# A change to a kernel

A Trainium2 kernel in Tile. Each change is traced through the code before it is run; then its result is given, and at the end why.

## The inputs

From the reference program:

~~~python
D_MODEL = 1024
BATCH = 1
SEQ = 1024
DEPTH = 2
GRID_W = 64
CTX_LEN = 256
N_EVEN = (DEPTH + 1) // 2
N_ODD = DEPTH // 2
LRU_W = D_MODEL // 2
LRU_HEADS = 8
LRU_HD = LRU_W // LRU_HEADS
LRU_C = 8.0
CONV_W = 4
CONV_LEFT = 2
FFT_W = D_MODEL - LRU_W
FFT_GROUPS = 8
FFT_GD = FFT_W // FFT_GROUPS
AB_IN = 2 * LRU_W + FFT_W
NA_HEADS = 16
NA_HD = D_MODEL // NA_HEADS
NA_KH = 8
NA_KW = 16
FFN_HIDDEN = -(-8 * D_MODEL // (3 * 256)) * 256
EPS = 1e-6
kernel_name = 'hybrid_rglru_fnet_natten_dit_block'
_drawn_inputs = setup_inputs
def setup_inputs(seed: int = 0) -> dict:
    key = jax.random.key(seed)
    ks = jax.random.split(key, 25)
    D, F = D_MODEL, FFN_HIDDEN
    u = jax.random.uniform(ks[20], (N_EVEN, 2, LRU_W), jnp.float32, minval=0.9, maxval=0.999)
    a0 = u ** (1.0 / LRU_C)
    return {
        'x': _normal(ks[0], (BATCH, SEQ, D), 1.0),
        'c': _normal(ks[1], (BATCH, D), 1.0),
        'ctx': _normal(ks[2], (BATCH, CTX_LEN, D), 1.0),
        'c_ctx': _normal(ks[3], (D,), 1.0),
        'w_mod': _normal(ks[4], (DEPTH, D, 6 * D), 0.5 * D ** -0.5),
        'b_mod': _normal(ks[5], (DEPTH, 6 * D), 0.02),
        'g_pre_mix': 1.0 + _normal(ks[6], (DEPTH, D), 0.02),
        'g_post_mix': 1.0 + _normal(ks[7], (DEPTH, D), 0.02),
        'g_pre_ffn': 1.0 + _normal(ks[8], (DEPTH, D), 0.02),
        'g_post_ffn': 1.0 + _normal(ks[9], (DEPTH, D), 0.02),
        'w_ffn_gate': _normal(ks[10], (DEPTH, D, F), D ** -0.5),
        'w_ffn_up': _normal(ks[11], (DEPTH, D, F), D ** -0.5),
        'w_ffn_down': _normal(ks[12], (DEPTH, F, D), F ** -0.5),
        'w_in_ab': _normal(ks[13], (N_EVEN, D, AB_IN), D ** -0.5),
        'conv_w': _normal(ks[14], (N_EVEN, CONV_W, LRU_W), CONV_W ** -0.5),
        'conv_b': _normal(ks[15], (N_EVEN, LRU_W), 0.02),
        'lru_w_a': _normal(ks[16], (N_EVEN, 2, LRU_HEADS, LRU_HD, LRU_HD), LRU_HD ** -0.5),
        'lru_b_a': _normal(ks[17], (N_EVEN, 2, LRU_W), 0.02),
        'lru_w_i': _normal(ks[18], (N_EVEN, 2, LRU_HEADS, LRU_HD, LRU_HD), LRU_HD ** -0.5),
        'lru_b_i': _normal(ks[19], (N_EVEN, 2, LRU_W), 0.02),
        'lru_lam': jnp.log(a0) - jnp.log1p(-a0),
        'w_out_ab': _normal(ks[21], (N_EVEN, LRU_W + FFT_W, D), (LRU_W + FFT_W) ** -0.5),
        'w_qkv_na': _normal(ks[22], (N_ODD, D, 3 * D), D ** -0.5),
        'rpb_na': _normal(ks[23], (N_ODD, NA_HEADS, 2 * NA_KH - 1, 2 * NA_KW - 1), 0.1),
        'w_out_na': _normal(ks[24], (N_ODD, D, D), D ** -0.5),
    }
def setup_inputs(seed=0):
    import zlib
    import numpy as np
    out = dict(_drawn_inputs(seed))
    spreads = {}
    factors = {'g_pre_mix': 6.827,
     'g_post_mix': 6.564,
     'g_pre_ffn': 5.192,
     'g_post_ffn': 7.08,
     'lru_b_a': 8.0,
     'lru_b_i': 8.0,
     'rpb_na': 8.0}
    for name, (base, spread) in spreads.items():
        noise = np.random.default_rng([zlib.crc32(name.encode()), seed]).standard_normal(out[name].shape)
        drawn = base * np.exp(spread * noise) if base else spread * noise
        out[name] = __import__('jax').numpy.asarray(drawn.astype(out[name].dtype))
    for name, factor in factors.items():
        out[name] = (out[name] * factor).astype(out[name].dtype)
    return out
~~~

## The kernel

This version passes the check below. Parts that the changes do not touch are left out, as marked.

~~~python
from contextlib import ExitStack
import numpy as np
import concourse.bass as bass
import concourse.tile as tile
from concourse import mybir
F32 = mybir.dt.float32
F32R = mybir.dt.float32r
BF16 = mybir.dt.bfloat16
AF = mybir.ActivationFunctionType
ALU = mybir.AluOpType
PSUM = bass.MemoryType.PSUM
DRAM = bass.MemoryType.DRAM
P = 128
D = 1024
T = 1024
L = 256
TT = T + L
KD = D // P
NF = 22
HEADS = 16
EPS = 1e-6
NEG = -1e30
SEQ = 'C1o N1o S0 D4 R0e R0o T2e H2e L2e T2o H2o L2o E0e E0o C0e N0e V3 A3'
PREP = 1
# ... lines 25 to 31 stand in the diff
DUS = (1, 2, 2, 1)
DU = 1
# ... lines 34 to 39 stand in the diff
MD = (2, 2)
NS = 10
NX = 4
DWD = 6
DX = (4, 1, 1)
KD1 = 2
KM = 0
DM = 0
PB = 1
# ... lines 49 to 51 left out
TS = 26
SBUF0, SBUF1 = 1, 2
BLOCKS = ((0, 1, 2, 3), (4, 5, 6, 7))
CTX = (-2, -1)
class Ahead:
    def __init__(self, loads, depth, ready=None):
        self.loads, self.depth, self.ready, self.got, self.at, self.done = list(loads), depth, ready, [], 0, 0
    def take(self):
        self.at += 1
        return self[self.at - 1]
    def __getitem__(self, i):
        if self.ready is None:
            self.load(i + self.depth + 1)
        else:
            self.load(i + 1)
            self.finish(i + self.ready + 1)
            self.load(i + self.depth + 1)
        return self.got[i]
    def load(self, n):
        while len(self.got) < min(n, len(self.loads)):
            self.got.append(self.loads[len(self.got)]())
    def run(self, n):
        for i in range(self.at, self.at + n):
            self[i]
        self.finish()
    def finish(self, n=None):
        n = len(self.got) if n is None else min(n, len(self.got))
        while self.done < n:
# ... lines 80 to 90 stand in the diff
        ps = kern.t(kern.pp, [P, 512], F32, "g")
        for q, x in enumerate(xs):
            kern.nc.tensor.transpose(ps[:, q * P:(q + 1) * P], x[:, k * P:(k + 1) * P], kern.ident)
        return ps
    def vectors(self, k):
        return self.kern.G[self.l][self.i][:, 0, k:k + 1], self.kern.mt[self.l][:, 3 * self.i, 0, k:k + 1]
    def modulated(self, ps, k, *dsts):
        scale, bias = self.vectors(k)
        for dst in dsts:
            self.kern.nc.scalar.activation(dst, ps, AF.Identity, bias=bias, scale=scale)
    def first(self, rows):
        for k in range(4):
            self.first_of(rows, k)
    def first_of(self, rows, k):
        kern = self.kern
        nc = kern.nc
        xs = [rows[m] for m in range(4)]
        r = kern.row()
# ... lines 109 to 111 left out
        scale, bias = self.vectors(k)
        u = self.unit("B11", k)
        nc.scalar.activation(c11, ps, AF.Copy, scale=scale)
        self.modulated(ps, k, u[:, 0])
        nc.vector.scalar_tensor_tensor(u[:, 1], c11, bias, u[:, 0].bitcast(F32), op0=ALU.add, op1=ALU.subtract)
        self.modulated(self.turned(xs, k + 4), k + 4, b21)
        u = self.unit("B21", k)
        kern.split(b21, u[:, 0], u[:, 1], "dve")
    def second(self, rows):
        kern = self.kern
        xs = [rows[m] for m in range(4, 8)]
        dve, pool = kern.nc.vector.tensor_tensor, kern.nc.gpsimd.tensor_tensor
        sub = ALU.subtract
        for k in range(4):
            r = self.row()
            b12, b22 = r[:, :512], r[:, 512:]
            u = self.unit("B22", k)
            self.modulated(self.turned(xs, k + 4), k + 4, b22, u[:, 0])
            dve(u[:, 1], b22, u[:, 0].bitcast(F32), op=sub)
            ps = self.turned(xs, k)
            self.modulated(ps, k, b12)
            c11, b21 = self.kept[k]
            r1, r2, r3, r4 = (kern.t(kern.yp, [P, 512], F32, "y", bufs=kern.ny) for _ in range(4))
            kern.nc.vector.scalar_tensor_tensor(r1, ps, self.vectors(k)[0], c11, op0=ALU.mult, op1=sub)
            pool(r3, b22, b12, op=sub)
            dve(r2, b22, r1, op=sub)
            pool(r4, b21, r2, op=sub)
            for n, r, e in (("T1", r1, dve), ("T2", r2, dve), ("T3", r3, pool), ("T4", r4, dve)):
                u = self.unit(n, k)
                kern.nc.scalar.activation(u[:, 0], r, AF.Copy)
                e(u[:, 1], r, u[:, 0].bitcast(F32), op=sub)
class Weights:
    def __init__(self, kern, l, cx):
        self.kern, self.l, self.at, self.extra = kern, l, 0 if cx else 512, None
    def tile(self, tag, n, dt=F32R):
        return self.kern.t(self.kern.uw, [P, 2, n], dt, tag)
    def load(self, f):
        kern = self.kern
        self.f = f
        pool = self.extra if f % 2 and self.extra else kern.uw
        self.raw = [kern.t(pool if n in EX else kern.uw, [P, 1024], F32, n) for n in ("rg", "ru")]
        for i in range(2):
            kern.nc.sync.dma_start(out=self.raw[i], in_=kern.a["w_gu"][self.l, f, i])
    def sums(self):
        rg, ru = self.raw
# ... lines 157 to 159 left out
        pool(rs[3], rg[:, h1], ru[:, h1], op=ALU.subtract)
        pool(rs[1], ru[:, h1], ru[:, h2], op=ALU.add)
        pool(rs[2], rs[1], rg[:, h1], op=ALU.subtract)
        pool(rs[4], rg[:, h2], rs[2], op=ALU.subtract)
    def gate(self):
        u = self.tile("ga", 1024)
        self.kern.split(self.raw[0], u[:, 0], u[:, 1])
        self.ga = u
# ... lines 168 to 172 left out
    def up(self):
        u, b = self.tile("up", 1024), self.at
# ... lines 175 to 177 left out
class Pairs(Weights):
    def load(self, j):
        kern = self.kern
        self.raw = [kern.t(kern.uw, [P, 1024], F32, n) for n in ("rg", "ru")]
        for i in range(2):
            kern.nc.sync.dma_start(out=self.raw[i], in_=kern.a["w_qk"][8 * i + j])
class PostNorm:
    def __init__(self, kern, ms, gains, src, store, fast=False):
        self.kern, self.ms, self.gains, self.src, self.put, self.fast = kern, ms, gains, src, store, fast
        self.ys, self.sss, self.xs = {}, {}, {}
    def load(self, tiles):
        for i in tiles:
            m = self.ms[i]
            x = self.xs[i] = self.kern.xrow(m)
            self.kern.nc.sync.dma_start(out=x, in_=self.src(m))
    def done(self, i, half, c, y=None):
        kern = self.kern
# ... lines 195 to 206 left out
        st = kern.t(kern.small, [P, 1], F32, "ss", bufs=8)
        nc.gpsimd.tensor_tensor(st, ss[:, 0:1], ss[:, 1:2], op=ALU.add)
        r = kern.rstd_of(st)
        x1, x2 = (x[:, 512 * h:512 * h + 512] for h in (1 - half, half))
# ... lines 211 to 213 left out
        add.tensor_tensor(x2, x2, y, op=ALU.add)
        self.put(m, x)
class Keep:
    def __init__(self, done):
        self.done = done
    def load(self, tiles):
        pass
class Kernel:
    def __init__(self, ctx, tc, a, out, dbg=None, stage=99):
        self.ctx, self.tc, self.nc, self.a, self.out = ctx, tc, tc.nc, a, out
        self.dbg = dbg or {}
        self.stage = stage
        self.uid = 0
        self.spl = []
    def pool(self, name, bufs=1, space=None, side=None, stack=None):
        kw = dict(name=name, bufs=bufs)
        if space is not None:
            kw["space"] = space
        if side is not None:
            kw["side"] = side
        if space is not DRAM:
            kw["reuse_waits"] = "tile"
        return (stack or self.ctx).enter_context(self.tc.tile_pool(**kw))
    def t(self, pool, shape, dt=F32, tag=None, bufs=None):
        self.uid += 1
        kw = {"name": f"{tag}_{self.uid}", "tag": tag}
        if bufs is not None:
            kw["bufs"] = bufs
        return pool.tile(list(shape), dt, **kw)
    def open_w(self):
        st = self.w_stack = ExitStack()
        self.wraw = self.pool("wraw", bufs=2, side="right", stack=st)
        self.wsp = self.pool("wsp", bufs=2, side="right", stack=st)
    def unit(self):
        return self.t(self.units, [P, 2, 512], F32R, "u")
    def raw(self):
        return self.t(self.raws, [P, 512], F32, "r")
    def row(self):
        return self.unit().bitcast(F32).rearrange("p q n -> p (q n)")
# ... lines 253 to 255 left out
    def split(self, src, hi, lo, eng="act"):
        nc = self.nc
        i = nc.scalar.activation(hi, src, AF.Copy) if eng == "act" else nc.vector.tensor_copy(hi, src)
        j = nc.vector.tensor_tensor(lo, src, hi.bitcast(F32), op=ALU.subtract)
        self.spl.append((i, j))
    def before(self, first, then):
        info = mybir.DependencyInfo(mybir.DependencyClass.NoSync, mybir.DependencyReason.DATA)
        self.tc.add_manual_dep(then.ins, first.ins.name, info, reason="issue order")
# ... lines 264 to 269 left out
    def wload(self, src, unit=None):
        raw = self.raw()
        self.nc.sync.dma_start(out=raw, in_=src)
        return lambda: self.halves(raw, unit)
    def halves(self, raw, unit=None):
# ... lines 275 to 292 left out
        self.mraw = self.pool("mraw", bufs=n, side="left", stack=self.mraw_stack)
    def setup(self):
        nc, a = self.nc, self.a
        self.t(self.pool("even", side="right"), [P, 8], F32, "even")
        cp = self.const = self.pool("const", side="left")
# ... lines 298 to 323 left out
        self.x2 = {m: self.t(self.dram, [P, D], F32, f"x2_{m}") for m in range(-2, 8)}
# ... lines 325 to 333 left out
        st = {}
# ... lines 335 to 347 left out
        st = {"acc": {}}
# ... lines 349 to 374 left out
    def mod_finish(self, l, g, ps, pp, tag):
        nc, a = self.nc, self.a
        bias = self.t(self.mraw, [P, 512], F32, "mraw")
        nc.sync.dma_start(out=bias, in_=a["bmod"][l, g])
        mr = self.t(self.modp, [P, 512], F32, f"mg{max(g, 1)}")
        nc.vector.tensor_tensor(mr, ps, bias, op=ALU.add)
# ... lines 381 to 383 left out
        src = tp.rearrange("p s (v kk r) -> p v kk s r", v=2, kk=2)
# ... lines 385 to 424 left out
    def mixer(self):
# ... lines 426 to 445 left out
        def unit(k, s):
            _, n, ms, w = segs[s]
            ps = self.t(tp, [P, 512], F32, "t")
            for i, m in enumerate(ms):
                nc.tensor.transpose(ps[:, i * P:(i + 1) * P], xt[m][:, k * P:(k + 1) * P], self.ident)
            u = hT[k, s]
            self.modulate_split(ps, 0, 0, k, ((0, n, w),), (hfp, "hf"), u[:, 0], u[:, 1])
        def quarter(q):
            st = {}
            def step(r):
# ... lines 456 to 459 left out
                for j in range(4):
                    k = 4 * r + j
                    raw = self.t(mrp, [P, 512], F32, "mraw")
                    src = a["w_mod"][0, k * P:(k + 1) * P, 0:2048].rearrange("p (v c) -> p v c", v=2)
# ... lines 464 to 466 left out
            def finish():
# ... lines 468 to 472 left out
                src = pt.rearrange("p (v i) (w r) -> p v i w r", v=2, w=2)
# ... lines 474 to 495 left out
        early = {i: [self.t(z0p, [P, 512], F32, "z", bufs=4) for _ in range(2)] for i in first}
# ... lines 497 to 623 left out
        def lru_unit(ct, d):
# ... lines 625 to 629 left out
            rg = self.t(lp, [P, TT], F32, "gt0")
# ... lines 631 to 680 left out
        mods = [f for g in (1, 2) for f in self.mod_steps(0, g, tp, "t")]
# ... lines 682 to 805 left out
    def tok_block(self, ntile, nk, act, post, mid=None, fillers=(), start=0, every=1, order=None, apart=0, then=None):
        us = Ahead([lambda k=k, half=half: act(k, half) for half in range(2) for k in range(nk)], self.du)
        def mm(ps, i, j, w):
            u = us[j][i // 4]
            c = slice(i % 4 * P, i % 4 * P + P)
            k = j % nk
            self.mm3(ps, (u[:, 0, c], u[:, 1, c]), (w[:, 0], w[:, 1]), k == 0, k == nk - 1)
        for half in range(2):
# ... lines 814 to 829 left out
            for n, i in enumerate(order or range(ntile)):
# ... lines 831 to 837 left out
                if then and half:
                    post.load(order[n + 2:n + 3])
                    if n in then:
                        then[n]()
    def out_proj0(self, store, mid_last, cxp, then):
# ... lines 843 to 845 left out
        def wload(bi, half, k):
            c = slice(512 * half, 512 * half + 512)
            if k < 4:
                return self.wload(a["w_out0"][k * P:(k + 1) * P, c])
            j = k - 4
            if bi and half:
                if j < 3:
                    last[j] = self.t(self.uw, [P, (1, 1, 2)[j], 2, 512], F32, ("rg", "ru", "ga")[j])
                r = last[min(j, 2)][:, j // 3]
            else:
                r = self.unit().bitcast(F32)
            ra, rb = r[:, 0], r[:, 1]
            nc.sync.dma_start(out=ra, in_=a["w_outf"][0, j * P:(j + 1) * P, c])
            nc.sync.dma_start(out=rb, in_=a["w_outf"][1, j * P:(j + 1) * P, c])
            nc.vector.scalar_tensor_tensor(ra, rb, self.fsgw[:, j:j + 1], ra, op0=ALU.mult, op1=ALU.add)
            return lambda: self.halves(ra, bi and half and (lambda: self.t(self.uw, [P, 2, 512], F32R, f"s{k - 3}")))
        self.ws = Ahead([lambda b=b, half=half, k=k: wload(b, half, k) for b in range(2) for half in range(2) for k in range(8)], DW, DS[0])
        for bi, ms in enumerate((BLOCKS[0], BLOCKS[1] + CTX)):
            units = {}
            def act(k, half):
                if k in units:
                    return units[k]
                y = self.y0[k]
                u = self.unit()
                src = y[:, L:TT].rearrange("p (r c) -> p c r", c=64)[:, 8 * ms[0]:8 * ms[0] + 32, :]
                dst = [u[:, q].rearrange("p (c r) -> p c r", r=16) for q in range(2)]
                self.split(src, dst[0], dst[1])
                units[k] = [u]
                if bi:
                    c = self.t(cxp, [P, 2, L], F32R, f"cx{k}")
                    self.split(y[:, :L], c[:, 0], c[:, 1])
                    units[k].append(c)
                return units[k]
            def src(m):
                return a["ctx"][(m + 2) * P:(m + 3) * P, :] if m < 0 else a["xcm"][m * P:(m + 1) * P, :]
            def mid():
                self.ws.finish()
                self.ystack.close()
                self.open_u()
                xc = self.t(self.uw, [P, 2, 1024], F32R, "up").bitcast(F32)
                self.xrow = lambda m: self.row() if m >= 0 else xc[:, m + 2]
                mid_last()
            post = PostNorm(self, ms, gg, src, store, FAST)
            self.tok_block(len(ms), 8, act, post, bi and mid or None, order=bi and (4, 5, 0, 1, 2, 3), apart=8, then=bi and then)
    def open_u(self):
        self.u_stack = ExitStack()
        self.uw = self.pool("uw", side="left", stack=self.u_stack)
        for n in "rg up s2 s3 s1 s4 ga ru".split():
            k = {"rg": 1024, "ru": 1024, "up": 2048, "ga": 2048}.get(n, 1024)
            self.t(self.uw, [P, k], F32, n)
    def open_main(self):
        st = self.main_stack = ExitStack()
        self.pp = self.pool("ps_main", bufs=4, space=PSUM, stack=st)
        self.u2 = ExitStack()
        self.units = self.pool("units", bufs=NU, side="right", stack=self.u2)
    def open_y(self, nx=0, side="left", ny=4):
        self.ny = ny
        st = self.y_stack = ExitStack()
        self.yp = self.pool("y", side=side, stack=st)
        if nx:
            xp = self.pool("x", bufs=nx, side=side, stack=st)
            self.xrow = lambda m: self.t(xp, [P, D], F32, "x")
        else:
            self.xrow = lambda m: self.row()
    def load_scale(self, ms, src):
        xs = {}
        for m in ms:
            x = xs[m] = self.row()
# ... lines 914 to 920 stand in the diff
        def turn(k):
# ... lines 922 to 928 stand in the diff
                + [lambda: load(CTX)] + [lambda k=k: turn(k) for k in range(KD)])
    def ffn_up(self, l, W, T, hd, cx=None, fillers=()):
        nc, pp = self.nc, self.pp
        st = ExitStack()
        tp = self.pool("ut", side="left", stack=st)
        if not cx:
            W.extra = self.pool("ux", side="left", stack=st)
        add, sub = ALU.add, ALU.subtract
        pool, dve = nc.gpsimd.tensor_tensor, nc.vector.tensor_tensor
# ... lines 938 to 945 left out
        def plain(w1, w2):
            ps = self.t(pp, [P, 512], F32, "d")
            for k in range(KD):
                u, at = W.u[w2 if k // 4 else w1]
                c = slice(at + k % 4 * P, at + k % 4 * P + P)
                self.mm3(ps[:, :L], (u[:, 0, c], u[:, 1, c]), (cx[k][:, 0], cx[k][:, 1]), k == 0, k == KD - 1)
            return ps[:, :L]
        late = lambda: None
        for f in range(NF):
            def keep(n, h, f=f):
                if cx:
# ... lines 957 to 960 left out
            more = f + 1 < NF
            if more:
                W.load(f + 1)
            p1 = self.t(tp, [P, 512], F32, "p1", bufs=PB if cx else 2)
            ha = self.t(tp, [P, 512], F32, "ha", bufs=PB if cx else 2)
            hb = self.t(tp, [P, 512], F32, "hb", bufs=1 if cx else 2)
            ua, ub = (self.t(tp, [P, 512], F32, n) for n in ("ua", "ub"))
            ps = prod("A11", "B11", "d")
            nc.scalar.activation(p1, ps, AF.Copy)
            ps = prod("A12", "B21", "d")
            dve(ha, ps, p1, op=add)
            late()
            nc.scalar.activation(ha, ha, AF.Silu)
            if cx:
                pg = plain("A11", "A12")
                hc = self.t(tp, [P, L], F32, "hc", bufs=2)
                nc.scalar.activation(hc, pg, AF.Silu)
# ... lines 978 to 982 left out
            p5 = prod("S1", "T1", "d")
            dve(ub, p5, ub, op=add)
# ... lines 985 to 988 left out
            dve(ua, ps, p1, op=add)
# ... lines 990 to 992 left out
            dve(hb, p5, ua, op=add)
            pool(hb, hb, ub, op=ALU.mult)
            if cx or f % 2:
# ... lines 996 to 1000 left out
            if not cx:
                if f % 2:
                    ha0, s3 = even
                    dve(s3, hb, s3, op=sub)
                    keep("S2", s3)
                    dve(ha0, s3, ha0, op=add)
# ... lines 1007 to 1009 left out
                def late(f=f, ha=ha, hb=hb, ub=ub, keep=keep):
                    if f % 2:
                        dve(ub, ha, s3, op=sub)
# ... lines 1013 to 1016 left out
            if cx:
                pu = plain("A21", "A22")
                dve(hc, pu, hc, op=ALU.mult)
                nc.sync.dma_start(out=hd[NF // 2 + f // 4][:, f % 4 * L:f % 4 * L + L], in_=hc)
            if more:
                W.up()
            if fillers:
                fillers.pop(0)()
        late()
# ... lines 1026 to 1036 stand in the diff
        h = Ahead([lambda b=b, i=i: load(b, i) for b in range(2) for i in range(NF // 2)], DH)
        hc = Ahead([lambda i=i: loadc(i) for i in range((NF + 3) // 4)], 1)
        for b, ms in enumerate(blocks):
            if b and between:
                between()
            def act(k, half, b=b, ms=ms):
                u = [self.unit()]
                with self.tc.issue_after(self.last[0].ins) if b + half + k == 0 else ExitStack():
                    self.split(h[NF // 2 * b + k // 2][:, k % 2], u[0][:, 0], u[0][:, 1])
                if len(ms) > 4:
                    u.append(self.unit())
# ... lines 1048 to 1054 stand in the diff
        wp = self.pool("wd", side="right", stack=st)
        up = self.pool("sp", bufs=NS, side="left", stack=st)
        cp = self.pool("c", side="left", stack=st)
        xp = self.pool("x", bufs=NX, side="left", stack=st)
        add, sub = ALU.add, ALU.subtract
        pool, dve = nc.gpsimd.tensor_tensor, nc.vector.tensor_tensor
        self.xrow = lambda m: self.t(xp, [P, D], F32, "x")
        unit, self.unit = self.unit, lambda: self.t(up, [P, 2, 512], F32R, "u")
        K = NF // 2
        w = {}
        def wload(r, c, k):
            u = w[r, c, k] = self.t(wp, [P, 512], F32, f"w{r}{c}{k}")
            o = (2 * k + r) * P
            nc.sync.dma_start(out=u, in_=self.a["w_down"][l, o:o + P, 512 * c:512 * c + 512])
# ... lines 1069 to 1072 left out
        def ahead(n):
            p, k = divmod(n, K)
            need = (n + 1, K + 2 * k + 2, 3 * K + k + 1)[p] if p < 3 else 4 * K
            while loads and 4 * K - len(loads) < need + DWD:
                wload(*loads.pop(0))
# ... lines 1078 to 1082 left out
        def wsplit(n):
            p, k = divmod(n, K)
            _, r, c = prods[p]
            return self.halves(w[r, c, k])
        xs = Ahead([lambda n=n: xload(n) for n in range(7 * K)], DX[0], DX[1])
        ws = Ahead([lambda n=n: wsplit(n) for n in range(7 * K)], DX[2])
        with self.tc.high_priority(HP):
            ahead(0)
            xs.load(DX[0])
            if HS:
                self.spl = []
                xs.finish(HS)
                ws.load(HS)
# ... lines 1096 to 1098 left out
        p1, c11, p5, u4 = ([self.t(cp, [P, 512], F32, f"{n}{i}") for i in range(4)] for n in ("p1", "c11", "p5", "u4"))
        gg = []
        posts = [PostNorm(self, ms, gg, src, store, True) for ms in BLOCKS]
        def combine(p, i, ps):
            if p == 0:
                nc.scalar.activation(p1[i], ps, AF.Copy)
            elif p == 1:
                dve(c11[i], ps, p1[i], op=add)
                posts[0].done(i, 0, c11[i], c11[i])
            elif p == 2:
                nc.scalar.activation(p5[i], ps, AF.Copy)
            elif p == 3:
                dve(p1[i], ps, p1[i], op=add)
                dve(u4[i], p1[i], p5[i], op=add)
# ... lines 1113 to 1115 left out
            elif p == 5:
                dve(p1[i], ps, p1[i], op=add)
                dve(p5[i], p1[i], p5[i], op=add)
                posts[1].done(i, 1, p5[i], p5[i])
            else:
                dve(p1[i], ps, p1[i], op=add)
                posts[1].done(i, 0, p1[i])
        def mm(ps, i, u, v, k):
            c = slice(i * P, i * P + P)
            self.mm3(ps, (u[:, 0, c], u[:, 1, c]), (v[:, 0], v[:, 1]), k == 0, k == K - 1)
        for p in range(7):
            ps = [self.t(pp, [P, 512], F32, "dg"[p % 2]) for _ in range(4)]
            n0 = p * K
            apart = KD1 if p == 6 else KM
            if p in (4, 6):
                posts[p // 6].load(range(4))
            kept = []
            for k in range(K):
                ahead(n0 + k)
                if n0 + k == 2:
                    gg.append(self.gain_rows(l, 2, 0, cp, pp, "g"))
                u, v = xs.take(), ws.take()
# ... lines 1138 to 1140 left out
                if k < K - apart:
                    for i in range(4):
                        mm(ps[i], i, u, v, k)
                else:
                    kept.append((u, v))
            for i in range(4):
                for z, (u, v) in enumerate(kept):
                    mm(ps[i], i, u, v, K - apart + z)
                combine(p, i, ps[i])
        st.close()
        self.unit = unit
    def value_loads(self, unit, s1):
# ... lines 1153 to 1155 left out
        def src(r, c, k):
            return w[(4 * r + k) * P:(4 * r + k + 1) * P, 2048 + 512 * c:2560 + 512 * c]
        def raw(r, c, k):
            u = self.raw()
            self.nc.sync.dma_start(out=u, in_=src(r, c, k))
            return u
        def later(u):
            return lambda: self.halves(u, unit)
        def sum1(k):
            a, b = raw(0, 1, k), raw(1, 1, k)
            pool(s1(k), a, b, op=add)
            return later(s1(k))
        def sum2(k):
            a = raw(0, 0, k)
            pool(s1(k), s1(k), a, op=sub)
            return later(s1(k))
        def sum4(k):
            a = raw(1, 0, k)
            pool(a, a, s1(k), op=sub)
            return later(a)
        def sum3(k):
# ... lines 1177 to 1190 stand in the diff
            v = c.rearrange("p (z c) -> p z c", c=64)
            nc.scalar.activation(hi, v, AF.Copy)
            nc.vector.tensor_tensor(lo, v, hi.bitcast(F32), op=ALU.subtract)
            nc.sync.dma_start(out=self.vd[:, m + 2, half].rearrange("p z c -> p (z c)"),
                              in_=u.bitcast(F32).rearrange("p z c -> p (z c)"))
        def mm(ps, u, w, start, stop):
            for i, p in enumerate(ps):
                c = slice(i * P, i * P + P)
                self.mm3(p, (u[:, 0, c], u[:, 1, c]), (w[:, 0], w[:, 1]), start, stop)
# ... lines 1200 to 1205 stand in the diff
                w = self.ws.take()
                mm(d, tb.u[("B11", "B21")[r], k], w, k == 0, k == 3)
                mm(g, cx[4 * r + k], w, r == 0 and k == 0, r == 1 and k == 3)
# ... lines 1209 to 1226 stand in the diff
                mm(ps, tb.u[name, k], self.ws.take(), k == 0, k == 3)
            return enumerate(ps)
        pool = nc.gpsimd.tensor_tensor
        for i, ps in product("g", "T1"):
            nc.scalar.activation(p5[i], ps, AF.Copy)
        u4 = [self.t(vp, [P, 512], F32, "y", bufs=self.ny) for _ in range(4)]
        for i, ps in product("d", "T2"):
            dve(p1[i], ps, p1[i], op=add)
            pool(u4[i], p1[i], p5[i], op=add)
        for i, ps in product("g", "B22"):
            dve(u4[i], ps, u4[i], op=add)
            put(4 + i, 0, u4[i])
        for i, ps in product("d", "T3"):
            dve(p1[i], ps, p1[i], op=add)
            pool(p5[i], p1[i], p5[i], op=add)
            put(4 + i, 1, p5[i])
        for i, ps in product("g", "T4"):
            dve(p1[i], ps, p1[i], op=add)
            put(i, 1, p1[i])
    def queries_and_keys(self, W, T, cx):
        nc, pp = self.nc, self.pp
        st = ExitStack()
        tp = self.pool("qt", side="left", stack=st)
        add = ALU.add
        pool, dve = nc.gpsimd.tensor_tensor, nc.vector.tensor_tensor
        def put(c, scale, dst):
            n = c.shape[-1]
            u = self.t(tp, [P, 2, 512], F32R, "qo", bufs=2)
            nc.scalar.activation(u[:, 0, :n], c, AF.Copy, scale=scale)
            nc.vector.scalar_tensor_tensor(u[:, 1, :n], c, scale, u[:, 0, :n].bitcast(F32), op0=ALU.mult, op1=ALU.subtract)
            nc.sync.dma_start(out=dst, in_=u[:, :, :n].bitcast(F32))
# ... lines 1258 to 1265 left out
        for j in range(8):
            q, kt = self.qd[j], self.kd[j]
            more = j < 7
            if more:
                W.load(j + 1)
            p1, ha, hb, ua, ub = (self.t(tp, [P, 512], F32, n) for n in ("p1", "ha", "hb", "ua", "ub"))
            ps = prod("A11", "B11", "d")
            nc.scalar.activation(p1, ps, AF.Copy)
            ps = prod("A12", "B21", "d")
            dve(ha, ps, p1, op=add)
            put(ha, 0.125, q[:, :, 0:512])
# ... lines 1277 to 1281 left out
            p5 = prod("S1", "T1", "d")
            dve(ub, p5, ub, op=add)
# ... lines 1284 to 1287 left out
            dve(ua, ps, p1, op=add)
            pool(ub, ub, ua, op=add)
            put(ub, 0.125, q[:, :, 512:])
            dve(ua, p7, ua, op=add)
            dve(hb, p5, ua, op=add)
            put(hb, 1.0, kt[:, :, L + 512:])
            ps = prod("A22", "T4", "g")
            dve(ua, ps, ua, op=add)
            put(ua, 1.0, kt[:, :, L:L + 512])
            ps = self.t(pp, [P, 512], F32, "d")
            for k in range(KD):
                u, at = W.u["A22" if k // 4 else "A21"]
                c = slice(at + k % 4 * P, at + k % 4 * P + P)
                self.mm3(ps[:, :L], (u[:, 0, c], u[:, 1, c]), (cx[k][:, 0], cx[k][:, 1]), k == 0, k == KD - 1)
            put(ps[:, :L], 1.0, kt[:, :, 0:L])
            if more:
                W.up()
        st.close()
    def attention(self):
        nc, a = self.nc, self.a
        st = ExitStack()
        def pin(i):
            self.tc.keep_in_program_order(i)
            return i
        self.kst = ExitStack()
        op_ = self.pool("oT", side="left", stack=self.kst)
        self.oT = [self.t(op_, [P, T], F32, f"oT{j}") for j in range(8)]
        sps = self.pool("ps_s", bufs=1, space=PSUM, stack=st)
# ... lines 1316 to 1322 stand in the diff
        for b in bint:
            nc.gpsimd.memset(b[:, 0:256], 0.0)
            nc.gpsimd.memset(b[:, 640:896], 0.0)
        nc.gpsimd.memset(bedge[0][:, 256:512], 0.0)
        nc.gpsimd.memset(bedge[1][:, 0:256], 0.0)
        sc = self.t(sps, [P, 1536], F32, "s")
        pts = []
        for i in range(2):
            pt = [self.t(ptp, [P, 6, 256], F32R, f"pt{i}{q}") for q in range(2)]
# ... lines 1332 to 1336 left out
        def prep(h):
# ... lines 1338 to 1340 left out
            kt = self.t(kd, [P, TT], F32, "kd")
            qt = self.t(qd, [P, 2, T], F32, "qd")
            for e in range(2):
                nc.sync.dma_start(out=kt[64 * e:64 * e + 64, :], in_=self.kd[j][own, e, :])
                nc.sync.dma_start(out=qt[64 * e:64 * e + 64, :, :], in_=self.qd[j][own, :, :])
# ... lines 1346 to 1355 left out
        def scores(n):
            h, i = divmod(n, 8)
            kt, qt, _ = heads[h]
            def local(i, at):
                ta, tb = max(i - 1, 0), min(i + 1, 7)
                nl = (tb - ta + 1) * P
                at = at - nl if at == 512 else at
                for q in range(2):
                    pin(nc.tensor.matmul(sc[:, at:at + nl], qt[:, q, i * P:(i + 1) * P], kt[:, L + ta * P:L + ta * P + nl],
                                     start=(q == 0), stop=(q == 1)))
            local(i, 512)
            for e in range(2):
                for q in range(2):
                    pin(nc.tensor.matmul(sc[:, 512 + L * e:512 + L * e + L], qt[:, q, (i + e) * P:(i + e + 1) * P], kt[:, 0:L],
                                     start=(q == 0), stop=(q == 1)))
            local(i + 1, 1024)
        live, pt_of, pos = {}, {}, {}
        def max_of(n):
# ... lines 1374 to 1378 left out
            w = nl + L
            ps = sc[:, 512 - nl:512 + L] if i % 2 == 0 else sc[:, 768:1024 + nl]
            bias = bedge[0] if i == 0 else bedge[1] if i == 7 else bi[:, 256:896] if i % 2 == 0 else bi[:, 0:640]
# ... lines 1382 to 1384 left out
            pin(nc.vector.tensor_tensor_reduce(out=s[:, :w], in0=ps, in1=bias[:, :w], op0=ALU.add, op1=ALU.min, scale=-1.0,
                                               scalar=3e38, accum_out=mx))
            live[n] = (s[:, :w], mx, sm, nl)
        def exp_of(n):
            s, mx, sm, _ = live[n]
            pin(nc.scalar.activation(s, s, AF.Exp, scale=-1.0, bias=mx, accum_out=sm))
# ... lines 1391 to 1393 left out
        def normal_of(n):
            s, _, sm, nl = live[n]
            pin(nc.gpsimd.tensor_tensor(s, s, sm.to_broadcast([P, nl + L]), op=ALU.mult))
        def turn(n):
            h, i = divmod(n, 8)
            pb, half = divmod(i, 2)
            pt = pt_of[n // 2] = pts[n // 2 % 2]
            s, _, _, nl = live.pop(n)
            tp = self.t(tps, [P, 5, P], F32, "pt")
            cx = [nl, nl + P] if half == 0 else [0, P]
            loc = [q * P + (L if half else 0) for q in range(nl // P)]
            if half == 0 and nl == 384:
                order, i0 = loc[0:1] + cx + loc[1:], 0
            else:
                order, i0 = cx + loc, 1
# ... lines 1409 to 1428 left out
        def rows(p):
# ... lines 1430 to 1441 left out
        def add(p):
            own, _ = rows(p)
# ... lines 1444 to 1462 left out
        st.close()
    def out_proj1(self, src, store, mid_last, then):
        gg = [self.gain_rows(1, 1, 0, self.yp, self.pp, "g")]
        self.ws = Ahead(self.wrows(self.a["w_out1"], 0, 8) * 2, DW, DS[2])
        for bi, ms in enumerate(BLOCKS):
            units = {}
            def act(k, half, ms=ms, units=units):
                if k not in units:
                    u = self.unit()
                    units[k] = [u]
                    self.split(self.oT[k][:, ms[0] * P:ms[0] * P + 512], u[:, 0], u[:, 1])
                return units[k]
            self.tok_block(len(ms), 8, act, PostNorm(self, ms, gg, src, store, FAST),
                           mid_last if bi else None, order=bi and range(4), apart=8, then=bi and then)
    def run(self):
# ... lines 1478 to 1480 left out
        self.raws = self.pool("raws", bufs=NR, side="right")
        self.open_main()
        cst = ExitStack()
        cp = self.pool("cx", side="right", stack=cst)
        self.open_y(side="right", ny=6)
        x1, x2, x3 = (lambda m: self.x1[m]), (lambda m: self.x2[m]), (lambda m: self.x3[m])
        cx, rows = [], {}
        def normed(m, apart=False):
            x = rows[m]
            if apart:
                rows[m] = self.row()
            self.norm_scale(x, rows[m])
        def first0():
            self.ws.run(8)
            for m in range(4):
                normed(m)
            tb.first(rows)
        def then0():
            W.load(0)
            W.sums()
            W.gate()
        def ctx0():
            for m in CTX:
                self.norm_scale(rows[m], rows[m])
            for k in range(KD):
                ps = self.t(self.pp, [P, 512], F32, "g")
                for z, m in enumerate(CTX):
                    nc.tensor.transpose(ps[:, z * P:(z + 1) * P], rows[m][:, k * P:(k + 1) * P], self.ident)
                u = self.t(cp, [P, 2, L], F32R, f"cx{k}")
                self.modulate_split(ps, 0, 1, k, ((0, L, 1),), (self.yp, "y"), u[:, 0], u[:, 1])
                cx.append(u)
        def store1(m, x):
            nc.sync.dma_start(out=self.x1[m], in_=x)
            rows[m] = x
        tb = Blocks(self, 0)
        W = Weights(self, 0, True)
        self.du = DUS[0]
        self.out_proj0(store1, first0, cp, {0: then0, 1: ctx0, 2: lambda: normed(4), 3: lambda: normed(5), 4: lambda: normed(6)})
        normed(7, True)
        W.splits()
        W.up()
        tb.second(rows)
        self.y_stack.close()
        hd = [self.t(self.dram, [P, 2, T], F32, f"hd{i}") for i in range(NF // 2)]
        hd += [self.t(self.dram, [P, 4 * L], F32, f"hc{i}") for i in range((NF + 3) // 4)]
        self.open_mraw(2)
        mods = [f for g in range(3) for f in self.mod_steps_dve(1, g, self.pp, "g", (0, 1) if g == 0 else (0,))]
        self.ffn_up(0, W, tb, hd, cx, mods[:9])
# ... lines 1529 to 1539 stand in the diff
        cx = []
        self.vd = self.t(self.dram, [P, 10, 2, 4, 256], F32, "vd")
        self.qd = [self.t(self.dram, [P, 2, T], F32, f"qd{j}") for j in range(8)]
        self.kd = [self.t(self.dram, [P, 2, TT], F32, f"kd{j}") for j in range(8)]
        def store2(m, x):
            nc.sync.dma_start(out=self.x2[m], in_=x)
# ... lines 1546 to 1553 stand in the diff
        s1 = {}
        def s1_of(k):
# ... lines 1556 to 1576 stand in the diff
        W.gate()
        W.splits()
        W.up()
        self.queries_and_keys(W, tb, cx)
# ... lines 1581 to 1586 stand in the diff
        self.open_y(6, side="right")
        tb = Blocks(self, 1)
        W = Weights(self, 1, False)
        rows.clear()
        def mid2():
            self.ws.run(8)
            for m in range(4):
                normed(m)
            tb.first(rows)
            self.kst.close()
            self.open_u()
        def then2():
            W.load(0)
            W.sums()
            W.gate()
        def store3(m, x):
            getattr(nc, STQ).dma_start(out=self.x3[m], in_=x)
            rows[m] = x
        self.du = DUS[2]
        self.out_proj1(x2, store3, mid2, {0: lambda: (then2(), normed(4)), 1: lambda: normed(5), 2: lambda: normed(6)})
        normed(7, True)
        W.splits()
        W.up()
        tb.second(rows)
        self.y_stack.close()
        hd = {(n, i): self.t(self.dram, [P, 2, 512], F32, f"h{n}{i}") for n in ("A11", "A12", "A22", "S1", "S2", "S3", "S4")
              for i in range((NF + 3) // 4)}
        self.ffn_up(1, W, tb, hd, None)
        self.u_stack.close()
        self.u2.close()
# ... lines 1617 to 1619 left out
        self.main_stack.close()
def dft_tables():
    def cs(n, rows, cols, scale):
        m = (np.arange(rows)[:, None] * np.arange(cols)[None, :]) % n
        ang = 2.0 * np.pi * m / n
        return (np.cos(ang) * scale).astype(np.float32), (np.sin(ang) * scale).astype(np.float32)
    cx, sx = cs(1024, 512, 512, 1.0 / 256.0)
# ... lines 1627 to 1632 left out
    return cx, sx, cc, sc, xd
def fourier_order():
    return [(g, j, True) for g in range(8) for j in range(33)] + [(g, j, False) for g in range(8) for j in range(1, 32)]
def prep(x, c, ctx, c_ctx, w_mod, b_mod, g_pre_mix, g_post_mix, g_pre_ffn, g_post_ffn, w_ffn_gate, w_ffn_up, w_ffn_down,
# ... lines 1637 to 1642 left out
    o["cc"] = np.stack([np.asarray(c)[0], np.asarray(c_ctx)]).reshape(2, KD, P).transpose(2, 1, 0)
# ... lines 1644 to 1655 left out
    o["gpre"] = np.stack([np.asarray(g_pre_mix), np.asarray(g_pre_ffn)], 1).reshape(2, 2, KD, P).transpose(3, 0, 1, 2)
# ... lines 1657 to 1667 left out
    cp = np.concatenate([np.asarray(conv_w)[0], np.asarray(conv_b)], 0)
# ... lines 1669 to 1682 left out
    order = fourier_order()
# ... lines 1684 to 1737 left out
~~~

## The check

Each version is built for the chip and then run in the instruction-level simulator with its race detector on. The run must end, and the outputs must be finite and agree with the reference within bounds. A version can fail by a data race, a semaphore race, a deadlock, NaN or inf, wrong values, a read of memory that it has not written, or a refusal by the build. The simulator fills memory that was never written with NaN and refuses most reads of bytes that still belong to an earlier tile. Tile gives a tile its slot at its first write; tiles of one tag take their slots in the order in which the code first writes them, while other ready work may be reordered; a deadlock over slots is found when the kernel is built.

## Change 1, to the kernel above

~~~diff
--- before.py
+++ after.py
@@ -25,7 +25,7 @@
 HIPRI = 600
 SBUFS = 6
 ORDER = 'qd kd bias s ot vd pt'
-ASIDE = 'left'
+ASIDE = ("qd", "kd", "bias")
 NU = 28
 DW = 4
 DS = (1, 2, 1, 1)
@@ -34,6 +34,7 @@
 DH = 2
 NR = 4
 KL = 8
+KL0 = 3
 EX = ("ru",)
 HP = 600
 HS = 1
@@ -80,11 +81,11 @@
             self.got[self.done] = self.got[self.done]()
             self.done += 1
 class Blocks:
-    def __init__(self, kern, l, i=1, row=None):
+    def __init__(self, kern, l, i=1, row=None, early=None):
         self.kern, self.l, self.i, self.u, self.kept = kern, l, i, {}, []
-        self.row = row or kern.row
+        self.row, self.early = row or kern.row, early or kern.unit
     def unit(self, name, k):
-        u = self.u[name, k] = self.kern.unit()
+        u = self.u[name, k] = self.early() if name in ("B11", "B21") else self.kern.unit()
         return u
     def turned(self, xs, k):
         kern = self.kern
@@ -914,7 +915,7 @@
             self.nc.sync.dma_start(out=x, in_=src(m))
             self.norm_scale(x, x)
         return xs
-    def turn_steps(self, tb, rows, src, cx, cp):
+    def turn_steps(self, tb, rows, src, cx, vp):
         nc = self.nc
         def load(ms):
             rows.update(self.load_scale(ms, src))
@@ -922,7 +923,7 @@
             ps = self.t(self.pp, [P, 512], F32, "g")
             for z, m in enumerate(CTX):
                 nc.tensor.transpose(ps[:, z * P:(z + 1) * P], rows[m][:, k * P:(k + 1) * P], self.ident)
-            u = self.t(cp, [P, 2, L], F32R, f"cx{k}")
+            u = self.t(vp["cx"], [P, 2, L], F32R, f"cx{k}")
             self.modulate_split(ps, 1, 0, k, ((0, L, 1),), None, u[:, 0], u[:, 1])
             cx.append(u)
         return ([lambda: load(BLOCKS[0])] + [lambda k=k: tb.first_of(rows, k) for k in range(4)]
@@ -1026,11 +1027,11 @@
         st.close()
     def ffn_down(self, l, blocks, hd, src, store, gg, fillers=((), ()), start=(0, 0), every=(1, 1), between=None):
         def load(b, i):
-            h = self.unit().bitcast(F32)
+            h = self.hunit().bitcast(F32) if b == 0 else self.unit().bitcast(F32)
             self.nc.sync.dma_start(out=h, in_=hd[i][:, :, 512 * b:512 * b + 512])
             return h
         def loadc(i):
-            h = self.row()
+            h = self.hunit("c", 2).bitcast(F32).rearrange("p q n -> p (q n)")
             n = min(4, NF - 4 * i) * L
             self.nc.sync.dma_start(out=h[:, :n], in_=hd[NF // 2 + i][:, :n])
             return h
@@ -1048,7 +1049,7 @@
                     self.split(hc[k // 4][:, k % 4 * L:k % 4 * L + L], u[1][:, 0, :L], u[1][:, 1, :L])
                 return u
             self.tok_block(len(ms), NF, act, PostNorm(self, ms, gg, src, store, b == 1 and l == 1), None, fillers[b], start[b], every[b],
-                           order=b and l and range(4), apart=KL)
+                           order=b and range(4), apart=KL if l else KL0)
     def ffn_down1(self, l, hd, src, store):
         nc, pp = self.nc, self.pp
         st = ExitStack()
@@ -1177,14 +1178,14 @@
             a, b = raw(0, 0, k), raw(0, 1, k)
             pool(a, a, b, op=sub)
             return later(a)
-        plain = [lambda r=r, c=c, k=k: self.wload(src(r, c, k), unit) for c in range(2) for r in range(2) for k in range(4)]
+        plain = [lambda r=r, c=c, k=k: self.wload(src(r, c, k), unit) for c in (1, 0) for r in range(2) for k in range(4)]
         sums = [lambda f=f, k=k: f(k) for f in (sum1, sum2, sum4, sum3) for k in range(4)]
         return plain + sums + [lambda k=k: self.wload(src(1, 1, k), unit) for k in range(4)]
     def values_of(self, vp, tb, rows, cx):
         nc, pp = self.nc, self.pp
         dve = nc.vector.tensor_tensor
         add = ALU.add
-        p1, p5 = ([self.t(vp, [P, 512], F32, f"{n}{i}") for i in range(4)] for n in ("p", "q"))
+        p5, p1 = ([self.t(vp, [P, 512], F32, f"{n}{i}") for i in range(4)] for n in ("q", "p"))
         def put(m, half, c):
             u = self.t(vp, [P, 2, 512], F32R, "vo", bufs=2).rearrange("p q (z c) -> p (q z) c", c=P)
             hi, lo = u[:, :, :64], u[:, :, 64:]
@@ -1200,6 +1201,12 @@
         def banks(tag, n=4):
             return [self.t(pp, [P, 512], F32, tag) for _ in range(n)]
         g = banks("g", 2)
+        for k in range(KD):
+            mm(g, cx[k], self.ws.take(), k == 0, k == KD - 1)
+        for i, m in enumerate(CTX):
+            put(m, 1, g[i])
+        tb.second(rows)
+        g = banks("g", 2)
         for r in range(2):
             d = banks("d")
             for k in range(4):
@@ -1209,18 +1216,12 @@
             if r == 0:
                 for i in range(4):
                     nc.scalar.activation(p1[i], d[i], AF.Copy)
-                tb.second(rows)
         for i in range(4):
             c = self.t(vp, [P, 512], F32, "y", bufs=self.ny)
             dve(c, d[i], p1[i], op=add)
             put(i, 0, c)
         for i, m in enumerate(CTX):
             put(m, 0, g[i])
-        g = banks("g", 2)
-        for k in range(KD):
-            mm(g, cx[k], self.ws.take(), k == 0, k == KD - 1)
-        for i, m in enumerate(CTX):
-            put(m, 1, g[i])
         def product(tag, name):
             ps = banks(tag)
             for k in range(4):
@@ -1316,7 +1317,7 @@
         tps = self.pool("ps_pt", bufs=2, space=PSUM, stack=st)
         ops = self.pool("ps_o", bufs=1, space=PSUM, stack=st)
         size = {"qd": 2, "kd": 2, "ot": 2, "vd": 2, "s": SBUFS}
-        pools = {n: self.pool(n, bufs=size.get(n, 1), side=ASIDE, stack=st) for n in ORDER.split()}
+        pools = {n: self.pool(n, bufs=size.get(n, 1), side="right" if n in ASIDE else "left", stack=st) for n in ORDER.split()}
         ptp, vd, bp, sp, ot, kd, qd = (pools[n] for n in ("pt", "vd", "bias", "s", "ot", "kd", "qd"))
         bint = [self.t(bp, [P, 896], F32, f"bi{i}") for i in range(2)]
         bedge = [self.t(bp, [P, 512], F32, f"be{e}") for e in range(2)]
@@ -1529,11 +1530,15 @@
         self.mraw_stack.close()
         self.u_stack.close()
         cst.close()
+        self.u2.close()
+        fst = ExitStack()
+        early = self.pool("early", bufs=8, side="right", stack=fst)
+        self.u2 = ExitStack()
+        self.units = self.pool("units", bufs=NU - 8, side="right", stack=self.u2)
         self.open_y(6, ny=6)
         self.open_mraw()
         gg = [self.gain_rows(0, 2, w, self.yp, self.pp, "g") for w in range(2)]
         cst = ExitStack()
-        cp = self.pool("cxq", side="right", stack=cst)
         vst = ExitStack()
         vp = {}
         rows.clear()
@@ -1546,8 +1551,13 @@
             if m >= 4:
                 rows[m] = self.row()
                 self.norm_scale(x, rows[m])
+        hst = ExitStack()
+        hp = self.pool("hrow", side="left", stack=hst)
+        self.hunit = lambda tag="h", n=3: self.t(hp, [P, 2, 512], F32R, tag, n)
         def between():
+            hst.close()
             self.mraw_stack.close()
+            vp["cx"] = self.pool("cxq", side="right", stack=cst)
             vp["u"] = self.pool("vu", bufs=4, side="right", stack=vst)
         def vrow():
             return self.t(vp["v"], [P, 1024], F32, "s1", bufs=2)
@@ -1556,21 +1566,24 @@
             if k // 2 not in s1:
                 s1[k // 2] = vrow()
             return s1[k // 2][:, 512 * (k % 2):512 * (k % 2) + 512]
-        tb = Blocks(self, 1, 0, vrow)
+        tb = Blocks(self, 1, 0, vrow, lambda: self.t(early, [P, 2, 512], F32R, "u"))
         down = self.wrows(self.a["w_down"][0], 0, NF)
         self.ws = Ahead(down * 2 + self.value_loads(lambda: self.t(vp["u"], [P, 2, 512], F32R, "u"), s1_of), DW, DS[1])
         self.du = DUS[1]
         self.ffn_down(0, (BLOCKS[0] + CTX, BLOCKS[1]), hd, x1, store2, gg,
-                      (mods[9:], self.turn_steps(tb, rows, x2, cx, cp)), (0, TS), (2, 1), between)
+                      (mods[9:], self.turn_steps(tb, rows, x2, cx, vp)), (0, TS), (2, 1), between)
         self.y_stack.close()
         self.u_stack = ExitStack()
         vp["v"] = self.yp = self.pool("v", side="left", stack=self.u_stack)
         vrow()
+        self.t(vp["v"], [P, 512], F32, "y", bufs=self.ny)
         self.values_of(vp["v"], tb, rows, cx)
         self.u_stack.close()
         vst.close()
         self.u_stack = ExitStack()
         self.uw = self.pool("uq", side="left", stack=self.u_stack)
+        for n in "rg ru ga s4 s1 s3 s2 up".split():
+            self.t(self.uw, [P, 2048 if n in ("ga", "up") else 1024], F32, n)
         W = Pairs(self, 1, True)
         W.load(0)
         W.sums()
@@ -1581,6 +1594,7 @@
         self.u_stack.close()
         cst.close()
         self.u2.close()
+        fst.close()
         self.main_stack.close()
         self.attention()
         self.open_main()
~~~

### Trace

1. Hunks in order.
- `ASIDE` becomes a tuple of pool names; `KL0 = 3` is added.
- `Blocks`: units `B11`, `B21` come from `early`, default `kern.unit`.
- `turn_steps`: `cx{k}` tiles come from `vp["cx"]`.
- `ffn_down`: block 0 loads and `loadc` use `self.hunit`; `order=b and range(4)`, `apart=KL0` for l = 0.
- `value_loads`: `plain` runs c = 1 first, then c = 0.
- `values_of`: `q` tiles are declared before `p`; the context half-1 product and `tb.second(rows)` move to the top.
- `attention`: pools `qd`, `kd`, `bias` move to the right side.
- `run`: `units` is reopened with 20 slots beside `early` (8); `hrow` is added; `cxq` opens in `between`; unused layout tiles are declared in `v` and `uq`; `fst.close()` is added.

2. Does the `hunit` call fit its signature? `self.t(hp, [P, 2, 512], F32R, tag, n)` puts `n` on `bufs`. Tag "h" has 3 slots, tag "c" has 2, each 2·512·4 = 4 KiB, so 20 KiB in all. `self.hunit` is set before `ffn_down(0, ...)`, the only printed caller. The DMA writes an F32 view from an F32 DRAM tile, so there is no cast on the sync queue.

3. Are 3 "h" slots enough? NF // 2 = 11 and DH = 2. `h[i]` calls `load(i + 3)`. At k = 0, loads 0, 1, 2 fill the three slots. At k = 2, `h[1]` loads tile 3, which needs tile 0's slot; tile 0 was last read by the split at k = 1. In half 1, `h[0]` is indexed again, and `self.got[0]` returns the tile loaded at the start, since `load` never reloads.

4. That second reading needs a closer look. `us` is built over `for half in range(2) for k in range(nk)`, and this `act` has no cache, so half 1 calls `self.split(h[0 + k // 2][:, k % 2], ...)` again for every k. Each of the 11 block-0 tiles is therefore read at k = 2i, 2i+1 of half 0 and again in half 1. All 11 stay live from their load until half 1. Step 3's release of tile 0 at k = 1 is wrong: its last reader is `act(1, 1)`, entry 23 of `us`.

5. With 28 "u" slots the old code held 11 + 6 such tiles, 17, and had 11 left for the split units and the rows. Now tag "h" has 3 slots. Tile 3's DMA needs a slot that tile 0, 1 or 2 releases, and the first release follows the half-1 splits of tile 0. Those splits, `act(0, 1)` and `act(1, 1)`, read only tile 0 and `hc[0]`, and write `self.unit()` tiles of tag "u". Tiles of one tag are first written in code order. The "u" tile of `act(6, 0)`, written by the split of `h[3]`, comes before the "u" tile of `act(0, 1)`. The cycle: load of tile 3 → release of tile 0 → split in `act(0, 1)` → first write of the earlier "u" tile in `act(6, 0)` → load of tile 3.

6. Does an unseen line break this? `h` has `2 · 11` loads indexed by `b`, not by half: `load(b, i) for b in range(2) for i in range(NF // 2)`, and `act` indexes `NF // 2 * b + k // 2`. Both lines are printed. `hc` has 6 loads, indexed `k // 4`, also without half. Lines 814 to 837 of `tok_block` are left out, but `mm` reads `us[j]` with `k = j % nk`, so j runs over both halves, and the weights list `down * 2` serves two blocks, each with both halves. `Ahead.__getitem__` runs the loads strictly in list order, so entry 22 calls `act(0, 1)`. Nothing printed caches the units of half 0; 22 × 2 units for block 0 could not be held in 20 or 28 slots anyway.

7. The "c" tag has the same shape of fault. Block 0 has `ms = BLOCKS[0] + CTX`, length 6 > 4, so `hc[k // 4]` is split on each call. (22 + 3) // 4 = 6 tiles, depth 1, 2 slots. At k = 0 tiles 0 and 1 load. At k = 4, `hc[1]` loads tile 2, which needs tile 0's slot, while tile 0 is read again at k = 0..3 of half 1. The split of `hc[2]` at k = 8 writes a "u" tile that precedes those of half 1. This is a second cycle. The printed condition is `if len(ms) > 4`, with no test on `half`.

8. A count against the passing code: 17 held tiles out of 28 in block 0, with `du = DUS[1] = 2` lookahead at two units per act and `apart = 8` kept entries if that applied, 16 more, would be 33 > 28. The old `order=b and l and range(4)` gave 0 for l = 0, so the `apart` path was presumably tied to `order` and idle there; those lines are left out. Without it, 17 + about 6 fits 28. The count agrees with tiles held over both halves and does not show a reload.

9. `early`: `first_of` makes `B11` and `B21` for k = 0..3, eight tiles for 8 slots. All are written before `values_of` reads them, so this count closes exactly.

10. Weight order in `values_of`. The new first product takes 8 entries, c = 1, rows `4 * r + k` = 0..7, against `cx[0..7]`, and stores half 1. The next 8 entries are c = 0 for `B11`, `B21` and the context half 0. The swap in `plain` matches the move.

11. `vrow` slots (tag "s1", bufs 2): `tb.second` uses `vrow` rows for k = 0..3, and `s1_of` holds two more for k // 2 = 0, 1. With DW = 4, after 8 takes the loads reach entry 11 at most, still plain; `sum1` starts at entry 16. The four `second` rows thus precede the `s1` tiles in code, and each is released within its own k. No cycle there.

12. PSUM: two "g" banks for the context, released by `put`, then four pairs of `turned` tiles, then `banks("g", 2)`, all within 4 slots. `vp["cx"]` is looked up inside `turn`, a block-1 filler, which runs after `between()` sets it. `hst.close()` precedes `mraw_stack.close()`, and `cst`, `u2`, `fst` close in reverse order of opening. Block 0's lookahead reaches loads 11 and 12, which use `self.unit()`, so nothing from `hp` is made after its close. Space totals cannot be formed from the printed pools.

13. Block 1 of `ffn_down` draws 11 `h` tiles, 4 normed rows, kept units and filler rows from 20 slots; it is tight but comes after block 0.

14. Weighing. Steps 4 to 7 give slot cycles on tags "h" and "c" from printed lines, independent of schedule: 11 tiles live in 3 slots and 6 in 2. Lack of space is possible but cannot be shown. The remaining doubt is the left-out body of `tok_block`. The forecast is a deadlock over slots, found when the kernel is built.

Verdict before the run: it deadlocks (chance of passing: 14 in 100).

### Result

The version deadlocked.

~~~text
DeadlockException: Deadlock detected!
Tile h_1503_8590 (needed by I-8591, InstDMACopy from kernel.py::1031) is waiting for a slot of tag 'h' of pool 'hrow' (bufs=3); all of that tag's slots are held by h_1494_8568, h_1495_8570, h_1496_8572.
Tile c_1526_8679 (needed by I-8680, InstDMACopy from kernel.py::1036) is waiting for a slot of tag 'c' of pool 'hrow' (bufs=2); all of that tag's slots are held by c_1498_8577, c_1499_8579.
Tile r_1561_8865 (needed by I-8866, InstDMACopy from kernel.py::273) is waiting for a slot of tag 'r' of pool 'raws' (bufs=4); all of that tag's slots are held by r_1532_8716, r_1536_8745, r_1547_8791, r_1551_8820.
Tile x_1900_10725 (needed by I-10726, InstDMACopy from kernel.py::193) is waiting for a slot of tag 'x' of pool 'x' (bufs=6); all of that tag's slots are held by x_1671_9431, x_1672_9433, x_1673_9435, x_1674_9437, x_1675_9439, x_1676_9441.
Tile acc_1714_9624 (needed by I-9625, InstTensorScalarPtr from kernel.py::359) is waiting for a slot of tag 'acc' of pool 'mraw' (bufs=2); all of that tag's slots are held by acc_1639_9297, acc_1689_9482.
Tile mraw_1717_9632 (needed by I-9633, InstDMACopy from kernel.py::331) is waiting for a slot of tag 'mraw' of pool 'mraw' (bufs=3); all of that tag's slots are held by mraw_1713_9622, mraw_1715_9626, mraw_1716_9629.
If the tiles on a line above must be live at the same time, raise bufs= for their tag or give some of them another tag.
  line 1747, in kernel: with _tile.TileContext(nc) as tc, ExitStack() as ctx:
~~~

## Trying a fix

Steps 4, 5 and 7 found this. Tag 'h' of 'hrow' (bufs=3) is held by h_1494, h_1495, h_1496, so h_1503 waits; tag 'c' (bufs=2) is held by c_1498, c_1499, so c_1526 waits. A repair must load the tiles afresh for each half.

~~~diff
--- before.py
+++ after.py
@@ -1036,6 +1036,6 @@
             self.nc.sync.dma_start(out=h[:, :n], in_=hd[NF // 2 + i][:, :n])
             return h
-        h = Ahead([lambda b=b, i=i: load(b, i) for b in range(2) for i in range(NF // 2)], DH)
-        hc = Ahead([lambda i=i: loadc(i) for i in range((NF + 3) // 4)], 1)
+        h = Ahead([lambda b=b, i=i: load(b, i) for b in range(2) for _ in range(2) for i in range(NF // 2)], DH)
+        hc = Ahead([lambda i=i: loadc(i) for _ in range(2) for i in range((NF + 3) // 4)], 1)
         for b, ms in enumerate(blocks):
             if b and between:
@@ -1044,8 +1044,8 @@
                 u = [self.unit()]
                 with self.tc.issue_after(self.last[0].ins) if b + half + k == 0 else ExitStack():
-                    self.split(h[NF // 2 * b + k // 2][:, k % 2], u[0][:, 0], u[0][:, 1])
+                    self.split(h[NF // 2 * (2 * b + half) + k // 2][:, k % 2], u[0][:, 0], u[0][:, 1])
                 if len(ms) > 4:
                     u.append(self.unit())
-                    self.split(hc[k // 4][:, k % 4 * L:k % 4 * L + L], u[1][:, 0, :L], u[1][:, 1, :L])
+                    self.split(hc[(NF + 3) // 4 * half + k // 4][:, k % 4 * L:k % 4 * L + L], u[1][:, 0, :L], u[1][:, 1, :L])
                 return u
             self.tok_block(len(ms), NF, act, PostNorm(self, ms, gg, src, store, b == 1 and l == 1), None, fillers[b], start[b], every[b],
~~~

Indices now only rise, so at most three 'h' and two 'c' tiles live, and every load of block 0 precedes `hst.close()`. Block 1 also holds about three `h` units instead of 11. The new risk is a fault that the deadlock hid: `tb.second` fills 20 unit slots while rows and `kept` tiles still occupy some, which closes only as the transposes release the rows. Space totals rest on left-out lines. A pass is more likely than not. Chance of passing: 66 in 100.

The patched version passed the check.

The run confirms that a load per half removes both cycles, and no second fault shows; the patched version was not run on a chip. The patch cures the fault but loads every slice of the `hd` tiles twice, once per half. "must load the tiles afresh" is too strong: 11 "h" and 6 "c" slots in `hunit` would also break both cycles, space untested. "closes only as the transposes release the rows" overlooks likely `kept` releases. Block 1's reload was not tested alone.

## Why change 1 failed

A slot is free for its next tile only after the last reader of the tile it holds, and tiles of one tag are first written in code order. The number of slots must therefore cover the tiles that have to be live at the same time; a prefetch beyond them may wait for a slot. Before the change, the 28 "u" slots held the tiles of block 0 through both halves, so reading them again in half 1 was harmless.

On a chip. The build stops while the instructions are being ordered, so no program exists and nothing reaches a chip.

The trace in hindsight. Step 4 decided it: `act` rereads each tile in half 1. The cycles of steps 5 and 7 hold, and the patched version has neither.

Step 3's "tile 0 was last read by the split at k = 1" is false; the last reader is entry 23, as step 4 corrected. Step 5's "17, and had 11 left", reused in step 8, omits lookahead loads 11 and 12: 19 held, 9 left. Its "and the rows" is also wrong for block 0, whose `PostNorm` rows come from pool `x` after `open_y(6, ny=6)`.

Step 6 leaned on left-out `wrows` and `tok_block` lines, and step 8 guessed about `apart`. The patched version builds with the same pools, which settles the space doubt. Step 13's doubt was not run as it stood, since the patch also shortens the lifetimes of block 1's `h` tiles.

To carry over. When prefetched tiles move to a tag with few slots, size `bufs` by the number of tiles that have to be live at the same time, each up to its last reader, not by lookahead depth alone, and check whether an outer loop indexes the same cached tile again.
